# A change to a kernel

A Trainium2 kernel in raw Bass. Each change is traced through the code before it is run; then its result is given, and at the end why.

## The inputs

From the reference program:

~~~python
D_MODEL = 1024
BATCH = 1
SEQ = 512
DEPTH = 2
N_MIXERS = 2
N_A = (DEPTH + 1) // 2
N_B = DEPTH // 2
HG_EXPAND = 128
HG_HEADS = D_MODEL // 128
HG_FDIM = HG_HEADS * HG_EXPAND
HG_VDIM = D_MODEL // HG_HEADS
HG_CHUNK = 64
FOX_HEAD_DIM = 64
FOX_HEADS = D_MODEL // FOX_HEAD_DIM
FOX_BLOCK = 128
D_FF = 4 * D_MODEL
N_MOD = 6
EPS = 1e-6
kernel_name = "hybrid_hgrn2_fox_adaln_block"
_drawn_inputs = setup_inputs
def setup_inputs(seed: int = 0) -> dict:
    key = jax.random.key(seed)
    ks = jax.random.split(key, 20)
    D, F = D_MODEL, HG_FDIM
    nrm = jax.random.normal
    return {
        "x": nrm(ks[0], (BATCH, SEQ, D), jnp.float32),
        "c": nrm(ks[1], (BATCH, D), jnp.float32),
        "w_mod": nrm(ks[2], (DEPTH, D, N_MOD * D), jnp.float32) * (0.5 * D ** -0.5),
        "b_mod": nrm(ks[3], (DEPTH, N_MOD * D), jnp.float32) * 0.02,
        "norm1_w": 1.0 + 0.05 * nrm(ks[4], (DEPTH, D), jnp.float32),
        "norm2_w": 1.0 + 0.05 * nrm(ks[5], (DEPTH, D), jnp.float32),
        "hg_w_in": nrm(ks[6], (N_A, D, 2 * F + 2 * D), jnp.float32) * D ** -0.5,
        "hg_w_out": nrm(ks[7], (N_A, D, D), jnp.float32) * D ** -0.5,
        "hg_lb": 0.5 * nrm(ks[8], (DEPTH + 1, F), jnp.float32),
        "hg_gn_w": 1.0 + 0.05 * nrm(ks[9], (N_A, HG_VDIM), jnp.float32),
        "fox_w_in": nrm(ks[10], (N_B, D, 4 * D + FOX_HEADS), jnp.float32) * D ** -0.5,
        "fox_b_f": jax.random.uniform(ks[11], (N_B, FOX_HEADS), jnp.float32, 1.0, 4.0),
        "fox_qn_w": 1.0 + 0.05 * nrm(ks[12], (N_B, FOX_HEAD_DIM), jnp.float32),
        "fox_kn_w": 1.0 + 0.05 * nrm(ks[13], (N_B, FOX_HEAD_DIM), jnp.float32),
        "fox_w_out": nrm(ks[14], (N_B, D, D), jnp.float32) * D ** -0.5,
        "mlp_w1": nrm(ks[15], (DEPTH, D, D_FF), jnp.float32) * D ** -0.5,
        "mlp_w2": nrm(ks[16], (DEPTH, D_FF, D), jnp.float32) * D_FF ** -0.5,
        "final_w": 1.0 + 0.05 * nrm(ks[17], (D,), jnp.float32),
    }
def setup_inputs(seed=0):
    import zlib
    import numpy as np
    out = dict(_drawn_inputs(seed))
    spreads = {}
    factors = {'norm1_w': 3.949,
     'hg_lb': 8.0,
     'hg_gn_w': 4.854,
     'fox_qn_w': 21.494,
     'fox_kn_w': 8.0,
     'norm2_w': 4.5}
    for name, (base, spread) in spreads.items():
        noise = np.random.default_rng([zlib.crc32(name.encode()), seed]).standard_normal(out[name].shape)
        drawn = base * np.exp(spread * noise) if base else spread * noise
        out[name] = __import__('jax').numpy.asarray(drawn.astype(out[name].dtype))
    for name, factor in factors.items():
        out[name] = (out[name] * factor).astype(out[name].dtype)
    return out
~~~

## The kernel

This version passes the check below. Parts that the changes do not touch are left out, as marked.

~~~python
import numpy as np
import concourse.bass as bass
import concourse.mybir as mybir
from concourse.alu_op_type import AluOpType as ALU
from contextlib import ExitStack
F32 = mybir.dt.float32
F32R = mybir.dt.float32r
BF16 = mybir.dt.bfloat16
U8 = mybir.dt.uint8
ACT = mybir.ActivationFunctionType
AX = mybir.AxisListType
P = 128
T = 512
TT = T // P
D = 1024
KT = D // P
EPS = 1e-6
HEADS = 16
DH = 64
GROUPS = 4
GH = 2
FH = 4
GW = D // GROUPS
FF = 4 * D
HALF = FF // 2 // P
Q_IN, Q_OUT, Q_MLP = 0, 8, 10
LAYER_QUADS = 26
QUADS = 2 * LAYER_QUADS
C_N1, C_N2, C_FIN, C_LB, C_GN, C_QN, C_KN, C_BF, C_BMOD = 0, 16, 32, 40, 64, 65, 66, 67, 68
C_ALL = C_BMOD + 96
SH1, SC1, G1, SH2, SC2, G2 = (8 * i for i in range(6))
MASKED = 8
SPLITS = 10
def build(nc, x_t, c_row, stream, mod_rows, w_forget, params, out_t):
    keep = ExitStack()
    with keep:
        def sem(name):
            return keep.enter_context(nc.semaphore(name))
        def sb(name, shape, dt, ctx=keep):
            return ctx.enter_context(nc.sbuf_tensor(name, shape, dt))
# ... lines 41 to 44 left out
        par = sb("par", [P, C_ALL], F32)
        mod = sb("mod", [P, 96], F32)
        gain = sb("gain", [P, 4 * KT], F32)
        small = sb("small", [P, 64], F32)
        dots = sb("dots", [P, 4], F32)
        qkw = sb("qkw", [P, 1], F32)
        ident = sb("ident", [P, P], F32)
        identb = sb("identb", [P, P], BF16)
        causal = sb("causal", [P, P], BF16)
        mhalf = sb("mhalf", [P, 32], F32)
        ssq = sb("ssq", [P, 64], F32)
        rst = sb("rst", [P, 64], F32)
        den = sb("den", [P, 64], F32)
        meand = sb("meand", [P, 2], F32)
        scr = [sb(f"scr{i}", [P, T], F32) for i in range(2)]
        sqb = sb("sqb", [P, T], F32)
        acc = sb("acc", [P, T], F32)
        layer0 = ExitStack()
        mring = sb("mring", [P, 2, D], F32, layer0)
        cb = sb("cb", [P, D], F32, layer0)
        masks = sb("masks", [P, MASKED, P], U8, layer0)
        lbc = sb("lbc", [P, 6 * KT], F32, layer0)
        hg = ExitStack()
        h0 = [sb(n, [P, KT, T], F32R, hg) for n in ("h0hi", "h0lo")]
        head0 = ExitStack()
        modf = sb("modf", [P, 2 * KT, D], F32, head0)
        head0.close()
        hq, hk, hf = (sb(n, [P, 2 * GH, T], F32, hg) for n in ("hq", "hk", "hf"))
        hv = sb("hv", [P, TT, T], F32, hg)
        hgate = sb("hgate", [P, GH, T], F32, hg)
# ... lines 75 to 101 left out
        fscr = nc.dram_tensor("negf", [HEADS, T], F32).ap()
        ps = [keep.enter_context(nc.psum_tensor(f"bank{i}", [P, T], F32)) for i in range(8)]
        raw_in = [sem(f"raw_in{i}") for i in range(4)]
        w_hi, w_lo = sem("w_hi"), sem("w_lo")
        pe_blk = sem("pe_blk")
        x_in = [sem(f"x_in{i}") for i in range(2)]
        par_in, wf_in, c_in = (sem(n) for n in ("par_in", "wf_in", "c_in"))
        modf_in = [sem(f"modf_in{i}") for i in range(KT)]
        mod_in = [sem(f"mod_in{i}") for i in range(2)]
        mod_used = sem("mod_used")
        mod_set = sem("mod_set")
        consts = sem("consts")
        masked = sem("masked")
        cact = sem("cact")
        scale_mul, scale_sum = sem("scale_mul"), sem("scale_sum")
        dv = sem("dv")
        gp = sem("gp")
        ac = sem("ac")
        lb_mx, lb_ex = sem("lb_mx"), sem("lb_ex")
        x_sq, x_upd = sem("x_sq"), sem("x_upd")
        x_acc = sem("x_acc")
        pe_half = sem("pe_half")
        n_sum, n_var, n_rst, n_bc = (sem(n) for n in ("n_sum", "n_var", "n_rst", "n_bc"))
        h_t, h_hi, h_lo = (sem(n) for n in ("h_t", "h_hi", "h_lo"))
        ev_q, ev_f, ev_v, ev_g = (sem(n) for n in ("ev_q", "ev_f", "ev_v", "ev_g"))
        kf = sem("kf")
        lvl, sel, qup, kup, kread = (sem(n) for n in ("lvl", "sel", "qup", "kup", "kread"))
# ... lines 129 to 142 left out
        ot_tr = sem("ot_tr")
        fy_t, fy_hi, fy_lo = (sem(n) for n in ("fy_t", "fy_hi", "fy_lo"))
        out_t_ready, out_done = sem("out_t_ready"), sem("out_done")
        SHARED = 3
        TH = T // 2
        NORM0_BANKS = ps[2:4]
        OUT_UPD, MLP_UPD, LAST_UPD = 12, 8, 10
        UPD_AT = [0, 12, 20, 30, 42, 50]
        SQ_AT = {1: 8, 2: 20, 3: 30, 4: 42}
        ADD_AT = {1: 7, 2: 16, 3: 23, 4: 32}
        SUMS_BANK = {1: (0, 6), 2: (2, 3), 3: (0, 6), 4: (2, 3)}
        SPREAD_BANK = {1: (4, 5), 2: (2, 3), 3: (4, 5), 4: (2, 3)}
        def from_w_out(n):
            return n in (1, 3)
        def part(th):
            return slice(TH * th, TH * th + TH)
        def norm_at(n, th):
            return 2 * n + th
        def h_at(n, th, k):
            return KT + 2 * KT * (n - 1) + KT * th + k + 1
        def squares_at(n, th):
            return SQ_AT[n] + ((8, 12) if from_w_out(n) else (8, 10))[th]
        def adds_at(n, th):
            return ADD_AT[n] + ((6, 9) if from_w_out(n) else (6, 7))[th]
# ... lines 167 to 169 left out
        UNITS = FH * TT
        full = [[i] for i in range(10)] + [[10, 11], [12, 13], [14, 15]]
        HALVES = [full] * (GROUPS - 1) + [[[0], [1], [2], [3]] + [[]] * 9]
        ENDS = [[[i // 2 for i in slot if i % 2] for slot in step] for step in HALVES]
        FHALVES = [[[u] for u in range(UNITS)]] * (GROUPS - 1) + [[[0], [1], [2], [], [3]] + [[]] * (UNITS - 5)]
        FENDS = [[[i // 2 for i in slot if i % 2] for slot in step] for step in FHALVES]
        TURN_ORDER = [[(0, 0), (1, 0), (0, 1), (1, 1)]] + [[(0, 0), (0, 1), (1, 0), (1, 1)]] * (GROUPS - 1)
        TURN_AT = {2: (0, 1, 1), 10: (1, 0, 0), 12: (1, 0, 1), 14: (1, 1, 0)}
        def unit(u):
            return u // (2 * TT), u // 2 % TT, u % 2
        def turns_done(s, f, w):
            return 4 * s + TURN_ORDER[s].index((f, w)) + 1
# ... lines 182 to 194 left out
        EARLY = KT - KT // GROUPS
        HPIECES = [0, 0, 0, 0, 2, 2, 2, 2, 2, 2, 4, 4, 4]
        FPIECES = [0, 0, 0, 2, 0, 2, 1, 2, 1, 1, 1, 1, 1, 1, 1, 2]
        V, S, G, PE = nc.vector, nc.scalar, nc.gpsimd, nc.tensor
# ... lines 199 to 202 left out
        def cols(t, i):
            return t[:, P * i:P * (i + 1)]
# ... lines 205 to 209 left out
        block = keep.enter_context(nc.Block())
        @block.sync
        def _(sp):
            sp.dma_start(cb[:, :], c_row.partition_broadcast(P)).then_inc(c_in, 16)
            sp.dma_start(par[:, :], params).then_inc(par_in, 16)
            for i in range(2):
                sp.dma_start(x[:, 4 * i:4 * i + 4, :], x_t[:, 4 * i:4 * i + 4, :]).then_inc(x_in[i], 16)
            def first_rows(k):
                rows = mod_rows[0:2 * KT].rearrange("(h m) p k -> p h m k", h=2)
                sp.dma_start(modf[:, :, :].rearrange("p (h m) k -> p h m k", h=2)[:, :, k, :],
                             rows[:, :, k, :]).then_inc(modf_in[k], 16)
            def weight(quad, j):
                sp.dma_start(raw[:, j, :], stream[bass.ds(quad * 4 + j, 1)].rearrange("b p n -> (b p) n")
                             ).then_inc(raw_in[j], 16)
            def modulation(m, s):
                sp.wait_ge(mod_used, m - 1)
                sp.dma_start(mring[:, s, :], mod_rows[bass.ds(m + 16, 1)].rearrange("b p n -> (b p) n")
                             ).then_inc(mod_in[s], 16)
            first_rows(0)
            first_rows(1)
            for j in range(4):
                weight(0, j)
            for k in range(2, KT):
                first_rows(k)
            for j in range(4):
                sp.wait_ge(w_lo, j + 1)
                weight(1, j)
                if j < 2:
                    sp.dma_start(mring[:, j, :], mod_rows[16 + j]).then_inc(mod_in[j], 16)
                else:
                    modulation(j, j % 2)
# ... lines 241 to 262 left out
        def _(act):
# ... lines 264 to 272 left out
            def square(n, upd, i, add, t, cols_, dst):
                act.wait_ge(x_upd, upd)
                act.wait_ge(x_acc, add)
                S.activation(dst[:, cols_], x[:, t, cols_], ACT.Square).then_inc(x_sq, 1)
            def square_half(n, th, t):
                r, full_ = (0, 4) if from_w_out(n) else (2, 6)
                upd = UPD_AT[r + 3 * (n > 2)] + full_ + (KT - full_) * th + t - full_ + 1
                add = ADD_AT[n] + full_ - 1 + (KT - full_ - 1) * th + t - full_
                square(n, upd, 0, add, t, part(th), sqb)
            act.wait_ge(c_in, 16)
            S.activation(cb[:, :], cb[:, :], ACT.Silu).then_inc(cact, 1)
            act.wait_ge(lb_mx, 1)
            S.activation(lbc[:, 24:48], lbc[:, 0:24], ACT.Exp).then_inc(lb_ex, 1)
            for k in range(KT):
                if k % 4 == 0:
                    act.wait_ge(x_in[k // 4], 16)
                if k >= 2:
                    act.wait_ge(x_acc, k - 1)
                S.activation((sqb, scr[0])[k % 2][:, :], x[:, k, :], ACT.Square).then_inc(x_sq, 1)
            for j in range(4):
                act.wait_ge(raw_in[j], 16)
                S.activation(whi[:, j, :], raw[:, j, :], ACT.Copy).then_inc(w_hi, 1)
            for k in range(KT):
                act.wait_ge(h_t, k + 1)
                S.activation(h0[0][:, k, :], scr[k % 2][:, :], ACT.Identity,
                             bias=mod[:, SH1 + k:SH1 + k + 1]).then_inc(h_hi, 1)
                if SHARED <= k + 1 < KT:
                    m = KT + k + 1
                    act.wait_ge(scale_mul, k + 2 - SHARED)
                    S.activation(modf[:, m, :], modf[:, m, :], ACT.Copy,
                                 accum_out=mod[:, m:m + 1]).then_inc(scale_sum, 1)
            def hg_dense(s, b):
                n = 6 + 8 * s + b
                g, j = s + 1, b % 2
                at = 2 * (g % 2) + j
                act.wait_ge(pe_blk, n + 1)
                if s < 0 and b < 6:
                    hi_ahead(n // 4, n % 4)
                if b < 2:
                    S.activation(hgate[:, j, :], ps[6 + j][:, :], ACT.Silu).then_inc(ev_g, 1)
                elif b < 4:
                    if g >= 2:
                        act.wait_ge(y_t, 2 * (g - 2) + 2)
                    S.activation(hq[:, at, :], ps[4 + j][:, :], ACT.Silu).then_inc(ev_q, 1)
                elif b < 6:
                    S.activation(hf[:, at, :], ps[6 + j][:, :], ACT.Sigmoid)
                    S.activation(hk[:, at, :], ps[6 + j][:, :], ACT.Sigmoid, scale=-1.0).then_inc(ev_f, 1)
                elif b == 7:
                    for i in range(2):
                        S.activation(hv[:, 2 * i:2 * i + 2, GW * (g % 2):GW * (g % 2) + GW],
                                     ps[(4 if g else 2) + i][:, :].rearrange("p (t v) -> p t v", v=GW), ACT.Copy).then_inc(ev_v, 1)
                if s >= 0 or b >= 6:
                    hi_ahead(n // 4, n % 4)
# ... lines 326 to 412 left out
            L = LAYER_QUADS
# ... lines 414 to 493 left out
        def _(pool):
# ... lines 495 to 502 left out
            G.tensor_copy(identb[:, :], ident[:, :]).then_inc(gp, 1)
            G.memset(causal[:, :], 0.0).then_inc(gp, 1)
            pool.wait_ge(gp, 5)
            G.affine_select(out=causal[:, :], in_=causal[:, :], compare_op=ALU.is_ge, fill=-3e38,
                            base=0, pattern=[[-1, P]], channel_multiplier=1).then_inc(gp, 1)
            pool.wait_ge(gp, 6)
            G.memset(dots[:, 0:1], 0.0).then_inc(consts, 1)
            n = 6
            for lv in range(MASKED):
                pool.wait_ge(gp, n)
                if lv:
                    m = 1 << (lv - 1)
                    nb = P // (2 * m)
                    v = scr[1][:, 0:P].rearrange("p (b h m) -> p b h m", h=2, m=m)
                    G.memset(v[:, :, 0, :], 0.0)
                    G.memset(v[:, :, 1, :], 1.0).then_inc(gp, 1)
                    pool.wait_ge(gp, n + 1)
                    G.affine_select(out=v[:, :, 1, :], in_=v[:, :, 1, :], compare_op=ALU.is_ge, fill=0.0,
                                    base=0, pattern=[[-2 * m, nb], [0, m]], channel_multiplier=1).then_inc(gp, 1)
                    pool.wait_ge(gp, n + 2)
                    G.affine_select(out=v[:, :, 1, :], in_=v[:, :, 1, :], compare_op=ALU.is_gt, fill=0.0,
                                    base=m, pattern=[[2 * m, nb], [0, m]], channel_multiplier=-1).then_inc(gp, 1)
                    pool.wait_ge(gp, n + 3)
                    G.tensor_copy(masks[:, lv, :], scr[1][:, 0:P]).then_inc(gp, 1)
                    n += 4
            pool.wait_ge(gp, n)
            G.memset(scr[1][:, 0:1], 0.0).then_inc(masked, 1)
            def lo(quad_plus, j):
                pool.wait_ge(w_hi, quad_plus * 4 + j + 1)
                G.tensor_tensor(wlo[:, j, :], raw[:, j, :], whi[:, j, :].bitcast(F32), ALU.subtract).then_inc(w_lo, 1)
            def root(ready, ready_at, n, done, at=0):
                pool.wait_ge(ready, ready_at)
                G.tensor_tensor(rst[:, at:at + n], ssq[:, at:at + n], mhalf[:, 0:n], ALU.pow).then_inc(done, 1)
            root(n_var, 1, TT, n_rst)
            for j in range(4):
                lo(0, j)
            pool.wait_ge(cact, 1)
            for k in range(SHARED, KT):
                pool.wait_ge(modf_in[k], 16)
                G.tensor_tensor(modf[:, KT + k, :], modf[:, KT + k, :], cb[:, :], ALU.mult).then_inc(scale_mul, 1)
            for s in range(GROUPS):
                p0 = 2 * (s % 2)
# ... lines 545 to 574 left out
        def _(pe):
            def split(quad, j):
                pe.wait_ge(w_hi, quad * 4 + j + 1)
                pe.wait_ge(w_lo, quad * 4 + j + 1)
            def product(out, w, k, hh, first, last):
                wh, wl = whi[:, w, P * k:P * k + P], wlo[:, w, P * k:P * k + P]
                PE.matmul(out, wh, hh[0], start=first, stop=False)
                PE.matmul(out, wh, hh[1], start=False, stop=False)
                return PE.matmul(out, wl, hh[0], start=False, stop=last)
            def feature_block(quad, j, bank, h, k0=0, first=True, last=True):
                split(quad, j)
                for k in range(KT):
                    mm = product(ps[bank][:, :], j, k, [h[0][:, k0 + k, :], h[1][:, k0 + k, :]],
                                 first and k == 0, last and k == KT - 1)
                mm.then_inc(pe_blk, 1)
# ... lines 590 to 595 left out
                    if between is not None and k in between:
                        between[k]()
                return mm
            def norm_0():
                sums, spread = NORM0_BANKS
                pe.wait_ge(x_acc, KT - 1)
                for t in range(TT):
                    PE.matmul(sums[:, t:t + 1], cols(acc, t), meand[:, 0:1], start=t == 0, stop=False,
                              skip_group_check=True)
                pe.wait_ge(x_sq, KT)
                for t in range(TT):
                    mm = PE.matmul(sums[:, t:t + 1], cols(scr[0], t), meand[:, 0:1], start=False, stop=True,
                                   skip_group_check=True)
                mm.then_inc(n_sum, 1)
                pe.wait_ge(n_rst, 1)
                for t in range(TT):
                    mm = PE.matmul(cols(spread, t), rst[:, t:t + 1].broadcast_to([P, P]), ident[:, :],
                                   start=True, stop=True)
                mm.then_inc(n_bc, 1)
            def sums(n, th):
                bank = ps[SUMS_BANK[n][th]]
                pe.wait_ge(x_acc, adds_at(n, th))
                pe.wait_ge(x_sq, squares_at(n, th))
                for i in range(2):
                    PE.matmul(bank[:, i:i + 1], cols(acc, 2 * th + i), meand[:, 0:1], start=i == 0, stop=False,
                              skip_group_check=True)
                for i in range(2):
                    mm = PE.matmul(bank[:, i:i + 1], cols(sqb, 2 * th + i), meand[:, 0:1], start=False, stop=True,
                                   skip_group_check=True)
                mm.then_inc(n_sum, 1)
# ... lines 626 to 632 left out
                                   start=True, stop=True)
                mm.then_inc(n_bc, 1)
            pe.wait_ge(consts, 1)
            norm_0()
            def half_feature(n, half, bank, h, between=None):
                if half == 0:
                    split(n // 4, n % 4)
                for k in range(4 * half, 4 * half + 4):
                    mm = product(ps[bank][:, :], n % 4, k, [h[0][:, k, :], h[1][:, k, :]], k == 0, k == KT - 1)
                    if between is not None and k == 4 * half + 1:
                        between()
                if half:
                    mm.then_inc(pe_blk, 1)
# ... lines 646 to 674 left out
                    half_feature(n, half, (6, 4, 6)[b // 2] + j, h0)
                else:
                    quarter_token(n, i - 12, 4 if g else 2, h0)
            def together(jobs, h, ready):
                for k in range(KT):
                    pe.wait_ge(h_lo, ready + k + 1)
                    for quad, j, bank in jobs:
                        if k == 0:
                            split(quad, j)
                        mm = product(ps[bank][:, :], j, k, [h[0][:, k, :], h[1][:, k, :]], k == 0, k == KT - 1)
                        if k == KT - 1:
                            mm.then_inc(pe_blk, 1)
            together([(0, j, 4 + j) for j in range(4)], h0, 0)
            for i in range(12, 16):
                hg_half(-1, i)
            def hg_core(s, slot):
# ... lines 691 to 830 left out
            L = LAYER_QUADS
# ... lines 832 to 982 left out
        def _(dve):
            chain = [0]
            def link(ins):
                chain[0] += 1
                ins.then_inc(dv, 1)
                dve.wait_ge(dv, chain[0])
            def eps_var(bank_cols, n, at=0):
                return V.tensor_scalar(ssq[:, at:at + n], bank_cols, EPS, None, ALU.add)
            def t_of_0(k):
                if k >= 2:
                    dve.wait_ge(h_lo, k - 1)
                V.scalar_tensor_tensor(out=scr[k % 2][:, :], in0=x[:, k, :], scalar=gain[:, k:k + 1],
                                       in1=NORM0_BANKS[1][:, :], op0=ALU.mult, op1=ALU.mult).then_inc(h_t, 1)
            def lower_0(k):
                dve.wait_ge(h_hi, k + 1)
                V.scalar_tensor_tensor(out=h0[1][:, k, :], in0=scr[k % 2][:, :],
                                       scalar=mod[:, SH1 + k:SH1 + k + 1],
                                       in1=h0[0][:, k, :].bitcast(F32), op0=ALU.add,
                                       op1=ALU.subtract).then_inc(h_lo, 1)
            def variance(n, th):
                dve.wait_ge(n_sum, norm_at(n, th))
                eps_var(ps[SUMS_BANK[n][th]][:, 0:2], 2, 2 * th).then_inc(n_var, 1)
            def normed_tokens(n, th, first, end, h, shift):
                if first == 0:
# ... lines 1007 to 1029 left out
            def lower(quad, j):
                dve.wait_ge(w_hi, quad * 4 + j + 1)
                V.tensor_tensor(wlo[:, j, :], raw[:, j, :], whi[:, j, :].bitcast(F32), ALU.subtract).then_inc(w_lo, 1)
# ... lines 1033 to 1054 left out
            link(V.reciprocal(small[:, 16:24], small[:, 8:16]))
            V.tensor_tensor(lbc[:, 0:8], lbc[:, 24:32], small[:, 16:24], ALU.mult)
            link(V.tensor_tensor(lbc[:, 8:16], small[:, 0:8], small[:, 16:24], ALU.mult))
            def first_dots(k):
                dve.wait_ge(modf_in[k], 16)
                for m in (k, KT + k) if k < SHARED else (k,):
                    ins = V.tensor_tensor_reduce(out=modf[:, m, :], in0=modf[:, m, :], in1=cb[:, :], scale=1.0,
                                                 scalar=0.0, op0=ALU.mult, op1=ALU.add, accum_out=mod[:, m:m + 1])
                link(ins)
                if k >= SHARED:
                    dve.wait_ge(scale_sum, k + 1 - SHARED)
                for m in (k, KT + k):
                    ins = V.tensor_tensor(mod[:, m:m + 1], mod[:, m:m + 1], par[:, C_BMOD + m:C_BMOD + m + 1], ALU.add)
                link(ins)
                link(V.scalar_tensor_tensor(out=gain[:, k:k + 1], in0=mod[:, SC1 + k:SC1 + k + 1], scalar=1.0,
                                            in1=par[:, C_N1 + k:C_N1 + k + 1], op0=ALU.add, op1=ALU.mult))
            link(V.memset(acc[:, :], 0.0))
            for k in range(KT - 1):
                dve.wait_ge(x_sq, k + 1)
                if k:
                    dve.wait_ge(x_acc, k)
                V.tensor_tensor(acc[:, :], acc[:, :], (sqb, scr[0])[k % 2][:, :], ALU.add).then_inc(x_acc, 1)
            dve.wait_ge(cact, 1)
            first_dots(0)
            dve.wait_ge(n_sum, 1)
            eps_var(NORM0_BANKS[0][:, 0:TT], TT).then_inc(n_var, 1)
            first_dots(1)
            dve.wait_ge(n_bc, 1)
            dve.wait_ge(masked, 1)
            t_of_0(0)
            for k in range(KT):
                if k + 1 < KT:
                    if k:
                        first_dots(k + 1)
                    t_of_0(k + 1)
                lower_0(k)
            def hg_dense(s, b):
                n, g, j = 6 + 8 * s + b, s + 1, b % 2
                if b in (4, 5):
                    at = 2 * (g % 2) + j
                    dve.wait_ge(ev_f, 2 * g + j + 1)
                    c = 2 * g + j
                    V.tensor_scalar(hf[:, at, :], hf[:, at, :], lbc[:, 8 + c:9 + c], lbc[:, c:c + 1],
                                    ALU.mult, ALU.add)
                    V.tensor_scalar(hk[:, at, :], hk[:, at, :], lbc[:, 8 + c:9 + c], None, ALU.mult).then_inc(kf, 1)
                if s < 0:
                    lower_ahead(n)
                elif n > 6:
                    lower_ahead(n - 1)
                modulation(n // 4, n % 4)
                if n == 31:
                    lower_ahead(31)
# ... lines 1107 to 1264 left out
            L = LAYER_QUADS
            def sums(g, w):
                for i in range(2):
                    dve.wait_ge(fx_q, 4 * g + 2 * w + i + 1)
                    V.tensor_reduce(out=ssq[:, 16 * w + 8 * i:16 * w + 8 * i + 8],
                                    in_=(sqb, acc)[i][:, :].rearrange("p (a d) -> p a d", d=DH), axis=AX.X,
                                    op=ALU.add).then_inc(fss, 1)
                dve.wait_ge(fss, 4 * g + 2 * w + 2)
                V.tensor_scalar(ssq[:, 16 * w:16 * w + 16], ssq[:, 16 * w:16 * w + 16], 1.0 / DH, EPS,
                                ALU.mult, ALU.add).then_inc(f_var, 1)
# ... lines 1275 to 1383 left out
            dve.wait_ge(fy_lo, KT)
            turnover(3, LAYER_QUADS + Q_OUT, 48 + G1, 6, h3, 48 + SH2)
            mlp(1, a1, 48 + G2, 10, None, None)
_INS = ("x_t", "c_row", "stream", "mod_rows", "w_forget", "params")
def _laid_out(i):
    def feature_block(w, n):
        return w[:, P * n:P * n + P].reshape(KT, P, P).transpose(1, 0, 2).reshape(P, D)
    def token_blocks(w, c0):
# ... lines 1392 to 1416 left out
        for half in range(2):
# ... lines 1418 to 1421 left out
                    blocks.append(feature_block(w2[k0:k0 + D], n))
    stream = np.stack(blocks)
    mod_rows = np.ascontiguousarray(i["w_mod"].transpose(0, 2, 1)).reshape(2 * 48, P, D)
    gate = np.zeros((D, P), np.float32)
    gate[:, 0:HEADS] = fox_in[:, 4 * D:]
    def columns(v):
        return v.reshape(-1, P).T
    bias = np.zeros((P, 1), np.float32)
    bias[0:HEADS, 0] = i["fox_b_f"][0]
    twice = [np.concatenate([i[n][0], i[n][0]])[:, None] for n in ("fox_qn_w", "fox_kn_w")]
    params = np.concatenate(
        [columns(i["norm1_w"].reshape(-1)), columns(i["norm2_w"].reshape(-1)), columns(i["final_w"]),
         columns(i["hg_lb"].reshape(-1)), i["hg_gn_w"][0][:, None], *twice, bias,
         columns(i["b_mod"].reshape(-1))], axis=1)
    x_t = np.ascontiguousarray(i["x"][0].T).reshape(KT, P, T).transpose(1, 0, 2)
    return {"x_t": x_t, "c_row": i["c"], "stream": stream, "mod_rows": mod_rows,
            "w_forget": feature_block(gate, 0), "params": params}
def kernel(**inputs):
    import concourse.bacc as bacc
    from concourse.bass_utils import run_bass_kernel_spmd
    laid = _laid_out({n: np.asarray(a) for n, a in inputs.items()})
    nc = bacc.Bacc("TRN2", target_bir_lowering=False, num_devices=1)
    arrays, args = {}, []
    for name in _INS:
        arrays[name] = np.ascontiguousarray(laid[name])
        args.append(nc.dram_tensor(name, arrays[name].shape, F32, kind="ExternalInput").ap())
    args.append(nc.dram_tensor("out_t", (P, KT, T), F32, kind="ExternalOutput").ap())
    build(nc, *args)
    r = run_bass_kernel_spmd(nc, [arrays], core_ids=[0])
    got = np.asarray(r.results[0]["out_t"])
    return np.ascontiguousarray(got.transpose(2, 1, 0).reshape(1, T, D))
~~~

## The check

Each version is built for the chip and then run in the instruction-level simulator with its race detector on. The run must end, and the outputs must be finite and agree with the reference within bounds. A version can fail by a data race, a semaphore race, a deadlock, NaN or inf, wrong values, a read of memory that it has not written, or a refusal by the build. The simulator fills memory that was never written with NaN and refuses most reads of bytes that still belong to an earlier tile.

## Change 1, to the kernel above

~~~diff
--- before.py
+++ after.py
@@ -27,11 +27,13 @@
 LAYER_QUADS = 26
 QUADS = 2 * LAYER_QUADS
 C_N1, C_N2, C_FIN, C_LB, C_GN, C_QN, C_KN, C_BF, C_BMOD = 0, 16, 32, 40, 64, 65, 66, 67, 68
-C_ALL = C_BMOD + 96
+C_C = C_BMOD + 96
+C_ALL = C_C + 8
 SH1, SC1, G1, SH2, SC2, G2 = (8 * i for i in range(6))
 MASKED = 8
 SPLITS = 10
-def build(nc, x_t, c_row, stream, mod_rows, w_forget, params, out_t):
+SHIFTS, SCALES = 2, 4
+def build(nc, x_t, stream, mod_rows, w_forget, params, out_t):
     keep = ExitStack()
     with keep:
         def sem(name):
@@ -47,6 +49,8 @@
         gain = sb("gain", [P, 4 * KT], F32)
         small = sb("small", [P, 64], F32)
         dots = sb("dots", [P, 4], F32)
+        csil = sb("csil", [P, KT], F32)
+        part_dot = sb("part_dot", [P, KT], F32)
         qkw = sb("qkw", [P, 1], F32)
         ident = sb("ident", [P, P], F32)
         identb = sb("identb", [P, P], BF16)
@@ -64,10 +68,12 @@
         cb = sb("cb", [P, D], F32, layer0)
         masks = sb("masks", [P, MASKED, P], U8, layer0)
         lbc = sb("lbc", [P, 6 * KT], F32, layer0)
+        mtmp = sb("mtmp", [P, P], F32, layer0)
         hg = ExitStack()
         h0 = [sb(n, [P, KT, T], F32R, hg) for n in ("h0hi", "h0lo")]
         head0 = ExitStack()
         modf = sb("modf", [P, 2 * KT, D], F32, head0)
+        xn = sb("xn", [P, KT, T], F32, head0)
         head0.close()
         hq, hk, hf = (sb(n, [P, 2 * GH, T], F32, hg) for n in ("hq", "hk", "hf"))
         hv = sb("hv", [P, TT, T], F32, hg)
@@ -104,15 +110,17 @@
         raw_in = [sem(f"raw_in{i}") for i in range(4)]
         w_hi, w_lo = sem("w_hi"), sem("w_lo")
         pe_blk = sem("pe_blk")
-        x_in = [sem(f"x_in{i}") for i in range(2)]
-        par_in, wf_in, c_in = (sem(n) for n in ("par_in", "wf_in", "c_in"))
-        modf_in = [sem(f"modf_in{i}") for i in range(KT)]
+        x_in = [sem(f"x_in{i}") for i in range(4)]
+        par_in, wf_in = sem("par_in"), sem("wf_in")
+        modf_in = [sem(f"modf_in{i}") for i in range(2 * KT)]
         mod_in = [sem(f"mod_in{i}") for i in range(2)]
         mod_used = sem("mod_used")
         mod_set = sem("mod_set")
         consts = sem("consts")
         masked = sem("masked")
-        cact = sem("cact")
+        cact, c_bc, cb_in = sem("cact"), sem("c_bc"), sem("cb_in")
+        sq0, add0, sq0_used = sem("sq0"), sem("add0"), sem("sq0_used")
+        mv, mv_used = sem("mv"), sem("mv_used")
         scale_mul, scale_sum = sem("scale_mul"), sem("scale_sum")
         dv = sem("dv")
         gp = sem("gp")
@@ -122,6 +130,7 @@
         x_acc = sem("x_acc")
         pe_half = sem("pe_half")
         n_sum, n_var, n_rst, n_bc = (sem(n) for n in ("n_sum", "n_var", "n_rst", "n_bc"))
+        h_32 = sem("h_32")
         h_t, h_hi, h_lo = (sem(n) for n in ("h_t", "h_hi", "h_lo"))
         ev_q, ev_f, ev_v, ev_g = (sem(n) for n in ("ev_q", "ev_f", "ev_v", "ev_g"))
         kf = sem("kf")
@@ -143,13 +152,12 @@
         ot_tr = sem("ot_tr")
         fy_t, fy_hi, fy_lo = (sem(n) for n in ("fy_t", "fy_hi", "fy_lo"))
         out_t_ready, out_done = sem("out_t_ready"), sem("out_done")
-        SHARED = 3
         TH = T // 2
         NORM0_BANKS = ps[2:4]
         OUT_UPD, MLP_UPD, LAST_UPD = 12, 8, 10
         UPD_AT = [0, 12, 20, 30, 42, 50]
-        SQ_AT = {1: 8, 2: 20, 3: 30, 4: 42}
-        ADD_AT = {1: 7, 2: 16, 3: 23, 4: 32}
+        SQ_AT = {1: 0, 2: 12, 3: 22, 4: 34}
+        ADD_AT = {1: 0, 2: 9, 3: 16, 4: 25}
         SUMS_BANK = {1: (0, 6), 2: (2, 3), 3: (0, 6), 4: (2, 3)}
         SPREAD_BANK = {1: (4, 5), 2: (2, 3), 3: (4, 5), 4: (2, 3)}
         def from_w_out(n):
@@ -210,14 +218,11 @@
         block = keep.enter_context(nc.Block())
         @block.sync
         def _(sp):
-            sp.dma_start(cb[:, :], c_row.partition_broadcast(P)).then_inc(c_in, 16)
             sp.dma_start(par[:, :], params).then_inc(par_in, 16)
-            for i in range(2):
-                sp.dma_start(x[:, 4 * i:4 * i + 4, :], x_t[:, 4 * i:4 * i + 4, :]).then_inc(x_in[i], 16)
-            def first_rows(k):
-                rows = mod_rows[0:2 * KT].rearrange("(h m) p k -> p h m k", h=2)
-                sp.dma_start(modf[:, :, :].rearrange("p (h m) k -> p h m k", h=2)[:, :, k, :],
-                             rows[:, :, k, :]).then_inc(modf_in[k], 16)
+            for i in range(4):
+                sp.dma_start(x[:, 2 * i:2 * i + 2, :], x_t[:, 2 * i:2 * i + 2, :]).then_inc(x_in[i], 16)
+            def first_rows(m):
+                sp.dma_start(modf[:, m, :], mod_rows[m]).then_inc(modf_in[m], 16)
             def weight(quad, j):
                 sp.dma_start(raw[:, j, :], stream[bass.ds(quad * 4 + j, 1)].rearrange("b p n -> (b p) n")
                              ).then_inc(raw_in[j], 16)
@@ -225,12 +230,13 @@
                 sp.wait_ge(mod_used, m - 1)
                 sp.dma_start(mring[:, s, :], mod_rows[bass.ds(m + 16, 1)].rearrange("b p n -> (b p) n")
                              ).then_inc(mod_in[s], 16)
-            first_rows(0)
-            first_rows(1)
-            for j in range(4):
-                weight(0, j)
-            for k in range(2, KT):
+            for k in range(KT):
+                first_rows(KT + k)
+                if k < 2:
+                    weight(0, 2 * k)
                 first_rows(k)
+                if k < 2:
+                    weight(0, 2 * k + 1)
             for j in range(4):
                 sp.wait_ge(w_lo, j + 1)
                 weight(1, j)
@@ -279,28 +285,43 @@
                 upd = UPD_AT[r + 3 * (n > 2)] + full_ + (KT - full_) * th + t - full_ + 1
                 add = ADD_AT[n] + full_ - 1 + (KT - full_ - 1) * th + t - full_
                 square(n, upd, 0, add, t, part(th), sqb)
-            act.wait_ge(c_in, 16)
-            S.activation(cb[:, :], cb[:, :], ACT.Silu).then_inc(cact, 1)
+            act.wait_ge(par_in, 16)
+            S.activation(csil[:, :], par[:, C_C:C_C + KT], ACT.Silu).then_inc(cact, 1)
             act.wait_ge(lb_mx, 1)
             S.activation(lbc[:, 24:48], lbc[:, 0:24], ACT.Exp).then_inc(lb_ex, 1)
-            for k in range(KT):
-                if k % 4 == 0:
-                    act.wait_ge(x_in[k // 4], 16)
-                if k >= 2:
-                    act.wait_ge(x_acc, k - 1)
-                S.activation((sqb, scr[0])[k % 2][:, :], x[:, k, :], ACT.Square).then_inc(x_sq, 1)
-            for j in range(4):
+            for i in range(4):
+                act.wait_ge(x_in[i], 16)
+                if i >= 2:
+                    act.wait_ge(add0, i - 1)
+                S.activation(scr[i % 2][:, :], x[:, 2 * i, :], ACT.Square).then_inc(sq0, 1)
+            act.wait_ge(c_bc, 1)
+            for i in range(2):
+                S.activation(cb[:, T * i:T * i + T], ps[i][:, :], ACT.Copy).then_inc(cb_in, 1)
+            def first_hi(j):
                 act.wait_ge(raw_in[j], 16)
                 S.activation(whi[:, j, :], raw[:, j, :], ACT.Copy).then_inc(w_hi, 1)
-            for k in range(KT):
+            def upper_0(k):
                 act.wait_ge(h_t, k + 1)
-                S.activation(h0[0][:, k, :], scr[k % 2][:, :], ACT.Identity,
-                             bias=mod[:, SH1 + k:SH1 + k + 1]).then_inc(h_hi, 1)
-                if SHARED <= k + 1 < KT:
-                    m = KT + k + 1
-                    act.wait_ge(scale_mul, k + 2 - SHARED)
+                if k >= 2:
+                    act.wait_ge(h_lo, k - 1)
+                else:
+                    act.wait_ge(n_sum, 1)
+                S.activation(scr[k % 2][:, :], xn[:, k, :], ACT.Identity, scale=gain[:, k:k + 1],
+                             bias=mod[:, SH1 + k:SH1 + k + 1]).then_inc(h_32, 1)
+                act.wait_ge(h_32, k + 1)
+                S.activation(h0[0][:, k, :], scr[k % 2][:, :], ACT.Copy).then_inc(h_hi, 1)
+            first_hi(0)
+            first_hi(1)
+            upper_0(0)
+            first_hi(2)
+            first_hi(3)
+            for k in range(1, KT):
+                if k >= SCALES:
+                    m = KT + k
+                    act.wait_ge(scale_mul, k - SCALES + 1)
                     S.activation(modf[:, m, :], modf[:, m, :], ACT.Copy,
                                  accum_out=mod[:, m:m + 1]).then_inc(scale_sum, 1)
+                upper_0(k)
             def hg_dense(s, b):
                 n = 6 + 8 * s + b
                 g, j = s + 1, b % 2
@@ -507,26 +528,26 @@
                             base=0, pattern=[[-1, P]], channel_multiplier=1).then_inc(gp, 1)
             pool.wait_ge(gp, 6)
             G.memset(dots[:, 0:1], 0.0).then_inc(consts, 1)
-            n = 6
-            for lv in range(MASKED):
+            at_gp = [6]
+            def mask(lv):
+                n = at_gp[0]
+                m = 1 << (lv - 1)
+                nb = P // (2 * m)
+                v = mtmp[:, :].rearrange("p (b h m) -> p b h m", h=2, m=m)
                 pool.wait_ge(gp, n)
-                if lv:
-                    m = 1 << (lv - 1)
-                    nb = P // (2 * m)
-                    v = scr[1][:, 0:P].rearrange("p (b h m) -> p b h m", h=2, m=m)
-                    G.memset(v[:, :, 0, :], 0.0)
-                    G.memset(v[:, :, 1, :], 1.0).then_inc(gp, 1)
-                    pool.wait_ge(gp, n + 1)
-                    G.affine_select(out=v[:, :, 1, :], in_=v[:, :, 1, :], compare_op=ALU.is_ge, fill=0.0,
-                                    base=0, pattern=[[-2 * m, nb], [0, m]], channel_multiplier=1).then_inc(gp, 1)
-                    pool.wait_ge(gp, n + 2)
-                    G.affine_select(out=v[:, :, 1, :], in_=v[:, :, 1, :], compare_op=ALU.is_gt, fill=0.0,
-                                    base=m, pattern=[[2 * m, nb], [0, m]], channel_multiplier=-1).then_inc(gp, 1)
-                    pool.wait_ge(gp, n + 3)
-                    G.tensor_copy(masks[:, lv, :], scr[1][:, 0:P]).then_inc(gp, 1)
-                    n += 4
-            pool.wait_ge(gp, n)
-            G.memset(scr[1][:, 0:1], 0.0).then_inc(masked, 1)
+                G.memset(v[:, :, 0, :], 0.0)
+                G.memset(v[:, :, 1, :], 1.0).then_inc(gp, 1)
+                pool.wait_ge(gp, n + 1)
+                G.affine_select(out=v[:, :, 1, :], in_=v[:, :, 1, :], compare_op=ALU.is_ge, fill=0.0,
+                                base=0, pattern=[[-2 * m, nb], [0, m]], channel_multiplier=1).then_inc(gp, 1)
+                pool.wait_ge(gp, n + 2)
+                G.affine_select(out=v[:, :, 1, :], in_=v[:, :, 1, :], compare_op=ALU.is_gt, fill=0.0,
+                                base=m, pattern=[[2 * m, nb], [0, m]], channel_multiplier=-1).then_inc(gp, 1)
+                pool.wait_ge(gp, n + 3)
+                G.tensor_copy(masks[:, lv, :], mtmp[:, :]).then_inc(gp, 1)
+                at_gp[0] += 4
+            for lv in (1, 2, 3):
+                mask(lv)
             def lo(quad_plus, j):
                 pool.wait_ge(w_hi, quad_plus * 4 + j + 1)
                 G.tensor_tensor(wlo[:, j, :], raw[:, j, :], whi[:, j, :].bitcast(F32), ALU.subtract).then_inc(w_lo, 1)
@@ -534,11 +555,16 @@
                 pool.wait_ge(ready, ready_at)
                 G.tensor_tensor(rst[:, at:at + n], ssq[:, at:at + n], mhalf[:, 0:n], ALU.pow).then_inc(done, 1)
             root(n_var, 1, TT, n_rst)
-            for j in range(4):
+            pool.wait_ge(w_lo, 1)
+            for j in range(1, 4):
                 lo(0, j)
-            pool.wait_ge(cact, 1)
-            for k in range(SHARED, KT):
-                pool.wait_ge(modf_in[k], 16)
+            for lv in range(4, MASKED):
+                mask(lv)
+            pool.wait_ge(gp, at_gp[0])
+            G.memset(mtmp[:, 0:1], 0.0).then_inc(masked, 1)
+            pool.wait_ge(cb_in, 2)
+            for k in range(SCALES, KT):
+                pool.wait_ge(modf_in[KT + k], 16)
                 G.tensor_tensor(modf[:, KT + k, :], modf[:, KT + k, :], cb[:, :], ALU.mult).then_inc(scale_mul, 1)
             for s in range(GROUPS):
                 p0 = 2 * (s % 2)
@@ -596,22 +622,38 @@
                     if between is not None and k in between:
                         between[k]()
                 return mm
+            def spread_c():
+                pe.wait_ge(cact, 1)
+                for k in range(KT):
+                    mm = PE.matmul(cols(ps[k // 4], k % 4), csil[:, k:k + 1].broadcast_to([P, P]), ident[:, :],
+                                   start=True, stop=True)
+                mm.then_inc(c_bc, 1)
             def norm_0():
-                sums, spread = NORM0_BANKS
-                pe.wait_ge(x_acc, KT - 1)
-                for t in range(TT):
-                    PE.matmul(sums[:, t:t + 1], cols(acc, t), meand[:, 0:1], start=t == 0, stop=False,
-                              skip_group_check=True)
-                pe.wait_ge(x_sq, KT)
-                for t in range(TT):
-                    mm = PE.matmul(sums[:, t:t + 1], cols(scr[0], t), meand[:, 0:1], start=False, stop=True,
-                                   skip_group_check=True)
-                mm.then_inc(n_sum, 1)
+                sums = NORM0_BANKS[0]
+                for i in range(4):
+                    pe.wait_ge(add0, i + 1)
+                    if i == 3:
+                        pe.wait_ge(sq0, 4)
+                    for a in ((sqb, acc)[i % 2], scr[1])[:2 if i == 3 else 1]:
+                        for t in range(TT):
+                            mm = PE.matmul(sums[:, t:t + 1], cols(a, t), meand[:, 0:1], start=i == 0 and t == 0,
+                                           stop=i == 3, skip_group_check=True)
+                    mm.then_inc(sq0_used if i < 3 else n_sum, 1)
+            def spread_0():
                 pe.wait_ge(n_rst, 1)
                 for t in range(TT):
-                    mm = PE.matmul(cols(spread, t), rst[:, t:t + 1].broadcast_to([P, P]), ident[:, :],
+                    mm = PE.matmul(cols(NORM0_BANKS[1], t), rst[:, t:t + 1].broadcast_to([P, P]), ident[:, :],
                                    start=True, stop=True)
                 mm.then_inc(n_bc, 1)
+            def row_dot(n, m):
+                pe.wait_ge(modf_in[m], 16)
+                pe.wait_ge(n_var, 1)
+                if n:
+                    pe.wait_ge((h_t, mv_used)[n % 2], (n + 1) // 2)
+                for k in range(KT):
+                    mm = PE.matmul(NORM0_BANKS[0][:, 16 + m:17 + m], cols(modf[:, m, :], k), csil[:, k:k + 1],
+                                   start=k == 0, stop=k == KT - 1, skip_group_check=True)
+                mm.then_inc(mv, 1)
             def sums(n, th):
                 bank = ps[SUMS_BANK[n][th]]
                 pe.wait_ge(x_acc, adds_at(n, th))
@@ -633,7 +675,12 @@
                                    start=True, stop=True)
                 mm.then_inc(n_bc, 1)
             pe.wait_ge(consts, 1)
+            spread_c()
             norm_0()
+            row_dot(0, SC1)
+            spread_0()
+            row_dot(1, SH1)
+            row_dot(2, SC1 + 1)
             def half_feature(n, half, bank, h, between=None):
                 if half == 0:
                     split(n // 4, n % 4)
@@ -675,16 +722,17 @@
                     half_feature(n, half, (6, 4, 6)[b // 2] + j, h0)
                 else:
                     quarter_token(n, i - 12, 4 if g else 2, h0)
-            def together(jobs, h, ready):
-                for k in range(KT):
-                    pe.wait_ge(h_lo, ready + k + 1)
-                    for quad, j, bank in jobs:
-                        if k == 0:
-                            split(quad, j)
-                        mm = product(ps[bank][:, :], j, k, [h[0][:, k, :], h[1][:, k, :]], k == 0, k == KT - 1)
-                        if k == KT - 1:
-                            mm.then_inc(pe_blk, 1)
-            together([(0, j, 4 + j) for j in range(4)], h0, 0)
+            later_dots = {(0, 1): (3, SH1 + 1), (0, 2): (4, SC1 + 2), (1, 1): (5, SC1 + 3)}
+            for k in range(KT):
+                pe.wait_ge(h_lo, k + 1)
+                for j in range(4):
+                    if k == 0:
+                        split(0, j)
+                    mm = product(ps[4 + j][:, :], j, k, [h0[0][:, k, :], h0[1][:, k, :]], k == 0, k == KT - 1)
+                    if k == KT - 1:
+                        mm.then_inc(pe_blk, 1)
+                    if (k, j) in later_dots:
+                        row_dot(*later_dots[k, j])
             for i in range(12, 16):
                 hg_half(-1, i)
             def hg_core(s, slot):
@@ -988,17 +1036,12 @@
                 dve.wait_ge(dv, chain[0])
             def eps_var(bank_cols, n, at=0):
                 return V.tensor_scalar(ssq[:, at:at + n], bank_cols, EPS, None, ALU.add)
-            def t_of_0(k):
-                if k >= 2:
-                    dve.wait_ge(h_lo, k - 1)
-                V.scalar_tensor_tensor(out=scr[k % 2][:, :], in0=x[:, k, :], scalar=gain[:, k:k + 1],
-                                       in1=NORM0_BANKS[1][:, :], op0=ALU.mult, op1=ALU.mult).then_inc(h_t, 1)
+            def normed_0(k):
+                V.tensor_tensor(xn[:, k, :], x[:, k, :], NORM0_BANKS[1][:, :], ALU.mult)
             def lower_0(k):
                 dve.wait_ge(h_hi, k + 1)
-                V.scalar_tensor_tensor(out=h0[1][:, k, :], in0=scr[k % 2][:, :],
-                                       scalar=mod[:, SH1 + k:SH1 + k + 1],
-                                       in1=h0[0][:, k, :].bitcast(F32), op0=ALU.add,
-                                       op1=ALU.subtract).then_inc(h_lo, 1)
+                V.tensor_tensor(h0[1][:, k, :], scr[k % 2][:, :], h0[0][:, k, :].bitcast(F32),
+                                ALU.subtract).then_inc(h_lo, 1)
             def variance(n, th):
                 dve.wait_ge(n_sum, norm_at(n, th))
                 eps_var(ps[SUMS_BANK[n][th]][:, 0:2], 2, 2 * th).then_inc(n_var, 1)
@@ -1055,39 +1098,70 @@
             link(V.reciprocal(small[:, 16:24], small[:, 8:16]))
             V.tensor_tensor(lbc[:, 0:8], lbc[:, 24:32], small[:, 16:24], ALU.mult)
             link(V.tensor_tensor(lbc[:, 8:16], small[:, 0:8], small[:, 16:24], ALU.mult))
-            def first_dots(k):
-                dve.wait_ge(modf_in[k], 16)
-                for m in (k, KT + k) if k < SHARED else (k,):
-                    ins = V.tensor_tensor_reduce(out=modf[:, m, :], in0=modf[:, m, :], in1=cb[:, :], scale=1.0,
-                                                 scalar=0.0, op0=ALU.mult, op1=ALU.add, accum_out=mod[:, m:m + 1])
-                link(ins)
-                if k >= SHARED:
-                    dve.wait_ge(scale_sum, k + 1 - SHARED)
-                for m in (k, KT + k):
-                    ins = V.tensor_tensor(mod[:, m:m + 1], mod[:, m:m + 1], par[:, C_BMOD + m:C_BMOD + m + 1], ALU.add)
-                link(ins)
-                link(V.scalar_tensor_tensor(out=gain[:, k:k + 1], in0=mod[:, SC1 + k:SC1 + k + 1], scalar=1.0,
-                                            in1=par[:, C_N1 + k:C_N1 + k + 1], op0=ALU.add, op1=ALU.mult))
-            link(V.memset(acc[:, :], 0.0))
-            for k in range(KT - 1):
-                dve.wait_ge(x_sq, k + 1)
-                if k:
-                    dve.wait_ge(x_acc, k)
-                V.tensor_tensor(acc[:, :], acc[:, :], (sqb, scr[0])[k % 2][:, :], ALU.add).then_inc(x_acc, 1)
-            dve.wait_ge(cact, 1)
-            first_dots(0)
+            V.tensor_scalar(small[:, 24:32], par[:, C_BMOD + SC1:C_BMOD + SC1 + KT], 1.0, None, ALU.add)
+            for i in range(4):
+                dve.wait_ge(x_in[i], 16)
+                if i >= 2:
+                    dve.wait_ge(sq0_used, i - 1)
+                b = (sqb, acc)[i % 2][:, :]
+                ins = V.tensor_tensor(b, x[:, 2 * i + 1, :], x[:, 2 * i + 1, :], ALU.mult)
+                if i < 3:
+                    link(ins)
+                    dve.wait_ge(sq0, i + 1)
+                    ins = V.tensor_tensor(b, b, scr[i % 2][:, :], ALU.add)
+                ins.then_inc(add0, 1)
+            def first_gain(k, total):
+                return V.tensor_scalar(gain[:, k:k + 1], total, small[:, 24 + k:25 + k], par[:, C_N1 + k:C_N1 + k + 1],
+                                       ALU.add, ALU.mult)
+            def gain_of_row(n, k):
+                dve.wait_ge(mv, n + 1)
+                return first_gain(k, NORM0_BANKS[0][:, 16 + SC1 + k:17 + SC1 + k]).then_inc(mv_used, 1)
+            def shift_of_row(n, k):
+                dve.wait_ge(mv, n + 1)
+                at = C_BMOD + SH1 + k
+                V.tensor_scalar(mod[:, SH1 + k:SH1 + k + 1], NORM0_BANKS[0][:, 16 + SH1 + k:17 + SH1 + k],
+                                par[:, at:at + 1], None, ALU.add).then_inc(h_t, 1)
+            def shift_dot(k):
+                dve.wait_ge(modf_in[SH1 + k], 16)
+                to = (part_dot[:, k:k + 1], mod[:, SH1 + k:SH1 + k + 1])
+                at = C_BMOD + SH1 + k
+                for i in range(2):
+                    half = modf[:, SH1 + k, T * i:T * i + T]
+                    ins = V.tensor_tensor_reduce(out=half, in0=half, in1=ps[i][:, :], scale=1.0,
+                                                 scalar=(par[:, at:at + 1], to[0])[i], op0=ALU.mult, op1=ALU.add,
+                                                 accum_out=to[i])
+                    if i == 0:
+                        link(ins)
+                return ins
             dve.wait_ge(n_sum, 1)
             eps_var(NORM0_BANKS[0][:, 0:TT], TT).then_inc(n_var, 1)
-            first_dots(1)
+            lower(0, 0)
+            gain_of_row(0, 0)
             dve.wait_ge(n_bc, 1)
+            normed_0(0)
+            shift_of_row(1, 0)
+            normed_0(1)
+            lower_0(0)
+            gain_of_row(2, 1)
+            shift_of_row(3, 1)
+            normed_0(2)
+            lower_0(1)
+            gain_of_row(4, 2)
+            dve.wait_ge(c_bc, 1)
+            shift_dot(2).then_inc(h_t, 1)
+            normed_0(3)
+            gain_of_row(5, 3)
+            shift_dot(3).then_inc(h_t, 1)
+            lower_0(2)
+            for k in range(4, KT):
+                normed_0(k)
+                shift_dot(k)
+                lower_0(k - 1)
+                dve.wait_ge(scale_sum, k - SCALES + 1)
+                first_gain(k, mod[:, SC1 + k:SC1 + k + 1]).then_inc(h_t, 1)
+            lower_0(KT - 1)
             dve.wait_ge(masked, 1)
-            t_of_0(0)
-            for k in range(KT):
-                if k + 1 < KT:
-                    if k:
-                        first_dots(k + 1)
-                    t_of_0(k + 1)
-                lower_0(k)
+            dve.wait_ge(cb_in, 2)
             def hg_dense(s, b):
                 n, g, j = 6 + 8 * s + b, s + 1, b % 2
                 if b in (4, 5):
@@ -1384,7 +1458,7 @@
             dve.wait_ge(fy_lo, KT)
             turnover(3, LAYER_QUADS + Q_OUT, 48 + G1, 6, h3, 48 + SH2)
             mlp(1, a1, 48 + G2, 10, None, None)
-_INS = ("x_t", "c_row", "stream", "mod_rows", "w_forget", "params")
+_INS = ("x_t", "stream", "mod_rows", "w_forget", "params")
 def _laid_out(i):
     def feature_block(w, n):
         return w[:, P * n:P * n + P].reshape(KT, P, P).transpose(1, 0, 2).reshape(P, D)
@@ -1422,6 +1496,8 @@
                     blocks.append(feature_block(w2[k0:k0 + D], n))
     stream = np.stack(blocks)
     mod_rows = np.ascontiguousarray(i["w_mod"].transpose(0, 2, 1)).reshape(2 * 48, P, D)
+    for m in list(range(SHIFTS)) + [KT + k for k in range(SCALES)]:
+        mod_rows[m] = feature_block(i["w_mod"][0], m)
     gate = np.zeros((D, P), np.float32)
     gate[:, 0:HEADS] = fox_in[:, 4 * D:]
     def columns(v):
@@ -1432,9 +1508,9 @@
     params = np.concatenate(
         [columns(i["norm1_w"].reshape(-1)), columns(i["norm2_w"].reshape(-1)), columns(i["final_w"]),
          columns(i["hg_lb"].reshape(-1)), i["hg_gn_w"][0][:, None], *twice, bias,
-         columns(i["b_mod"].reshape(-1))], axis=1)
+         columns(i["b_mod"].reshape(-1)), columns(i["c"].reshape(-1))], axis=1)
     x_t = np.ascontiguousarray(i["x"][0].T).reshape(KT, P, T).transpose(1, 0, 2)
-    return {"x_t": x_t, "c_row": i["c"], "stream": stream, "mod_rows": mod_rows,
+    return {"x_t": x_t, "stream": stream, "mod_rows": mod_rows,
             "w_forget": feature_block(gate, 0), "params": params}
 def kernel(**inputs):
     import concourse.bacc as bacc
~~~

### Trace

1. Diff in order.
- Constants: `C_C`, `C_ALL` = 172, `SHIFTS` 2, `SCALES` 4; `c_row` goes.
- SBUF: `csil`, `part_dot`, `mtmp`, and `xn` in `head0` above `modf`.
- Semaphores: four `x_in`, sixteen `modf_in`, new `c_bc`, `cb_in`, `sq0`, `add0`, `sq0_used`, `mv`, `mv_used`, `h_32`. `SQ_AT` drops 8, `ADD_AT` drops 7.
- sync: one DMA per `modf` row.
- scalar: Silu of c columns, four squares, copies of `ps[0:2]` to `cb`, `upper_0`.
- gpsimd: masks through `mtmp`, `lo` only for j 1..3.
- tensor: `spread_c`, new `norm_0`, `spread_0`, six `row_dot`, the unrolled `together`.
- vector: square sums, gains, shifts, `normed_0`.
- host: six `mod_rows` as feature blocks, c in `params`.

2. Space. Assume the four left-out lines 41 to 44 hold x, raw, whi and wlo at 16384 bytes each: 65536. Small and scratch tensors sum to 11660, layer0 to 8192+4096+1024+192+512 = 14016, h0 to 32768, `modf` to 65536, `xn` to 16384. The total is 205900. The Trainium skill's SBUF page gives about 208 KiB usable, so everything up to `xn` fits by about 7 KB. Those lines are not printed, which leaves some risk.

3. Squares. Vector i=0 writes `sqb`, links, waits `sq0` 1, adds `scr[0]`, `add0` 1. Scalar i=2 rewrites `scr[0]` after `add0` 1; i=3 rewrites `scr[1]` after `add0` 2. Vector i=2 reuses `sqb` after `sq0_used` 1, and i=3 reuses `acc` after 2. At i=3 no add happens; tensor waits `add0` 4 and `sq0` 4, then sums `acc` and `scr[1]`. All eight squares are counted: pairs 0/1, 2/3, 4/5, and 6 with 7. The first matmul alone has start, and columns 1..3 find cleared bits and overwrite, as the PSUM page states.

4. Does removing `memset(acc)` leave a hole later? Old norm 0 made seven adds for seven squares; norm 1 has `adds_at` ADD+9 for its longer half, one add fewer per seven squares, which fits a first square stored straight in `acc` through `dst`. The counter bases move together: 20-8=12, 30-8=22, 42-8=34; 16-7=9, 23-7=16, 32-7=25. Consistent.

5. `spread_c`: `csil[:,k]` broadcast as stationary against `ident` gives out[m,n]=csil[n,k] in `ps[k//4]`, block k%4. `ident` is covered by `consts`. Could scalar's copies of `ps[0:2]` meet vector's `shift_dot(2)` reads in the same banks? `shift_dot(2)` follows `lower_0(1)`, which waits `h_hi` 2, and scalar raises that after both copies on its FIFO. Ordered.

6. `row_dot` values: row block [p, 128k+n] = w[128k+p, 128m+n], times silu(c[128k+p]), summed over k: the right dot for feature 128m+n. Rows 0,1 and 8..11 are rewritten on the host, exactly those used by SH1+0,1 and SC1+0..3. `ascontiguousarray` of the transposed array is a copy, so writable.

7. Bank 2 is shared by tensor writes and vector reads. Row_dot 0 waits `n_var` 1, so `eps_var` has read. n=1 waits `mv_used` 1 (gain 0). n=2 waits `h_t` 1 (shift 0). n=3 waits `mv_used` 2 (gain 1). n=4 waits `h_t` 2 (shift 1). n=5 waits `mv_used` 3 (gain 2). Each read is gated by `mv` n+1. Start flags clear bits only, and every previous column has been read. No collision remains. Columns are 24..27 and 16,17, clear of 0..3.

8. Does the chain turn into a deadlock? Vector `shift_of_row(3,1)` needs `mv` 4, from tensor after (k=0,j=1). That needs `h_lo` 1, already raised by `lower_0(0)`, and `w_hi` 2, `w_lo` 2. Scalar issues `first_hi(0)`, `first_hi(1)` before `upper_0(0)`; `w_lo` 1 comes from vector `lower(0,0)`, 2 from gpsimd after its wait. `mv` 5 needs `w_hi` 3, issued after `upper_0(0)`, whose `h_t` 1 is reached. `mv` 6 needs (1,1): `h_lo` 2, from `lower_0(1)` before it. Nothing circular.

9. `h_t` totals: shifts 0,1 give 1,2; `shift_dot` 2,3 give 3,4; `first_gain` 4..7 give 5..8. At k=4 `normed_0(4)` and `shift_dot(4)` precede the increment on the same in-order engine, so `upper_0(4)` finds `xn`, `mod` and `gain`. Scalar k=4 waits `scale_mul` 1, raises `scale_sum` 1, and only then waits `h_t` 5; vector waits `scale_sum` 1. At k=7 both are 4. Closed at both ends.

10. `scr` reuse: `upper_0(0)` and (1) wait `n_sum`, after vector's adds and tensor's reads. k>=2 waits `h_lo` k-1, the last reader of that slot. The `h_32` wait orders scalar's own read-back; vector's read waits `h_hi`.

11. Same-engine vector reads: `part_dot` is read as a scalar after `link`; `small[:,24:32]` is followed by linked operations before use; the gain is (dot + b + 1)·norm weight. `shift_dot` has one PSUM tensor input, which is legal, and its halves add bias + first half + second half. A tensor AP as the reduce's initial value is new; the Trainium skill does not say how this builder method takes it.

12. `w_lo` from two engines: gpsimd waits `w_lo` 1 before `lo(0,1)`, so the increments are ordered. Gp counts: 6+7·4 = 34, as before. `mtmp` reuse is held by `wait_ge(gp, n)`. `masked` and `cb_in` are waited by vector before the mask and `cb` users; gpsimd waits `cb_in` 2 itself.

13. Aliasing: `hq`..`hgate` lie under `modf`. All row DMAs are waited by their reader. The first later writers follow `pe_blk`, hence `h_lo` 8, hence `upper_0(7)`. `xn` sits higher, over tensors in lines left out; their writers are unseen and not guessed at. Banks 0, 1 and 3 are last read before `lower_0(6)`, and bank 2 before `lower_0(2)`, ahead of the token blocks.

14. Weighing: no printed line yields a fault. The riskiest new access is the tensor/vector alternation in bank 2, closed by `pe.wait_ge((h_t, mv_used)[n % 2], (n + 1) // 2)`. Residual risk is the AP initial value, the unseen `xn` aliases and space. The forecast is a pass.

Verdict before the run: it passes the check (chance of passing: 82 in 100).

### Result

The version passed the check. It also gave the right result on a Trainium2 chip.

## Why change 1 passed

A near version failed with a semaphore race:

~~~text
SemaphoreRace: SP (I-78) waits for semaphore $105 w_lo >= 1, which can be met by DVE (I-9409) (incremented it to 1) and also by Pool (I-2026) (incremented it to 2): on hardware the wait may pass after either.
~~~

From that version to this one:

~~~diff
--- before.py
+++ after.py
@@ -556,4 +556,5 @@
                 G.tensor_tensor(rst[:, at:at + n], ssq[:, at:at + n], mhalf[:, 0:n], ALU.pow).then_inc(done, 1)
             root(n_var, 1, TT, n_rst)
+            pool.wait_ge(w_lo, 1)
             for j in range(1, 4):
                 lo(0, j)
@@ -649,5 +650,5 @@
                 pe.wait_ge(n_var, 1)
                 if n:
-                    pe.wait_ge((h_t, mv_used)[n % 2] if n < 5 else mv_used, (n + 1) // 2)
+                    pe.wait_ge((h_t, mv_used)[n % 2], (n + 1) // 2)
                 for k in range(KT):
                     mm = PE.matmul(NORM0_BANKS[0][:, 16 + m:17 + m], cols(modf[:, m, :], k), csil[:, k:k + 1],
~~~

The easiest place to break was `w_lo`, because its first four increments now come from two engines. In the kernel before the change, Pool's `lo(0, j)` made all four in order, and that protected SP's `sp.wait_ge(w_lo, j + 1)`. Now vector's `lower(0, 0)` makes the first and Pool's `lo(0, 1)` to `lo(0, 3)` make the rest.

The `w_hi` waits order each subtraction after scalar's split, but they do not order the two engines against each other. The line `pool.wait_ge(w_lo, 1)` does: Pool cannot increment until vector's increment has landed, so 1 always means block 0 is lowered.

The near version lacks that line. Its other differing line, the wait in `row_dot`, picks the same semaphore and value for every n from 1 to 5, so it changes nothing. Its message names SP's wait for `w_lo >= 1`, which DVE (I-9409) or Pool (I-2026) could meet. The instructions are likely SP's wait before `weight(1, 0)`, `lower(0, 0)` and `lo(0, 1)`. With Pool first, SP could reload `raw[:, 0, :]` while vector still reads it; that outcome was not run.

The deciding rule is in the message: a wait must not be satisfiable by either of two increments without the other when nothing orders them. The other bank and buffer handoffs have their own waits, such as `mv` with `mv_used` or `h_t`.

The trace in hindsight. The forecast was right. Step 12 decided it: "gpsimd waits `w_lo` 1 before `lo(0,1)`, so the increments are ordered". The near run supports exactly that. Step 14 instead ranked the bank 2 alternation as riskiest, which the waits in step 7 close.

Step 4 is false in "ADD+9 for its longer half": the halves are equal, and 9 is the count over both, with 12 squares. Its "one add fewer per seven squares" holds within a half: of the 8 squares, 7 reach `acc` with 6 adds and the last stays in `sqb`. The bases it recomputes are right.

Step 2 assumed the sizes in left-out lines, and step 13 left the tensors under `xn` open. Step 11 left open the tensor initial value of the reduce. The pass settles space and that operand for the build and simulator, and the correct chip run supports the operand there too.

To carry over. When part of a counted series of increments moves to another engine, check, for each wait on an intermediate value, that every increment it does not count is ordered after that wait or after the increments it counts. Waits on the inputs of each increment need not supply that order.
